# A change to a kernel

A Trainium2 kernel in Tile. Each change is traced through the code before it is run; then its result is given, and at the end why.

## The inputs

From the reference program:

~~~python
D_MODEL = 1024
BATCH = 1
SEQ = 1024
DEPTH = 1
N_MIXERS = 2
EXPAND = 2
D_INNER = EXPAND * D_MODEL
SSD_HEAD_DIM = 64
SSD_HEADS = D_INNER // SSD_HEAD_DIM
SSD_GROUPS = 8
SSD_STATE = 128
SSD_CONV = 5
SSD_CHUNK = 128
CONV_DIM = D_INNER + 2 * SSD_GROUPS * SSD_STATE
SSD_IN = D_INNER + CONV_DIM + 2 * SSD_HEADS
POOL_WINDOWS = (2, 4, 8, 16)
POOL_GROUPS = len(POOL_WINDOWS)
POOL_GROUP_DIM = D_INNER // POOL_GROUPS
POOL_IN = 2 * D_INNER
EPS = 1e-6
DT_MIN = 1e-3
DT_MAX = 1e-1
kernel_name = "bidir_ssd_pool_hybrid"
_drawn_inputs = setup_inputs
def setup_inputs(seed: int = 0) -> dict:
    key = jax.random.key(seed)
    ks = jax.random.split(key, 20)
    n_ssd = len(range(0, DEPTH, N_MIXERS))
    n_pool = DEPTH - n_ssd
    f32 = jnp.float32
    x = jax.random.normal(ks[0], (BATCH, SEQ, D_MODEL), f32)
    norm_w = 1.0 + 0.02 * jax.random.normal(ks[1], (DEPTH, D_MODEL), f32)
    ssd_w_in = jax.random.normal(ks[2], (n_ssd, D_MODEL, SSD_IN), f32) * D_MODEL ** -0.5
    ssd_conv_w = jax.random.normal(ks[3], (n_ssd, SSD_CONV, CONV_DIM), f32) * SSD_CONV ** -0.5
    ssd_conv_b = 0.02 * jax.random.normal(ks[4], (n_ssd, CONV_DIM), f32)
    dt0 = jnp.exp(jax.random.uniform(ks[5], (n_ssd, 2, SSD_HEADS), f32,
                                     math.log(DT_MIN), math.log(DT_MAX)))
    ssd_dt_bias = dt0 + jnp.log(-jnp.expm1(-dt0))
    ssd_a_log = jnp.log(jax.random.uniform(ks[6], (n_ssd, 2, SSD_HEADS), f32, 1.0, 16.0))
    ssd_d = 1.0 + 0.1 * jax.random.normal(ks[7], (n_ssd, SSD_HEADS), f32)
    ssd_norm_w = 1.0 + 0.02 * jax.random.normal(ks[8], (n_ssd, D_INNER), f32)
    ssd_w_out = jax.random.normal(ks[9], (n_ssd, D_INNER, D_MODEL), f32) * D_INNER ** -0.5
    pool_w_in = jax.random.normal(ks[10], (n_pool, D_MODEL, POOL_IN), f32) * D_MODEL ** -0.5
    pool_mix_w = jax.random.normal(ks[11], (n_pool, POOL_GROUPS, POOL_GROUP_DIM, POOL_GROUP_DIM),
                                   f32) * POOL_GROUP_DIM ** -0.5
    pool_scale = 1.0 + 0.1 * jax.random.normal(ks[12], (n_pool, D_INNER), f32)
    pool_w_out = jax.random.normal(ks[13], (n_pool, D_INNER, D_MODEL), f32) * D_INNER ** -0.5
    final_norm_w = 1.0 + 0.02 * jax.random.normal(ks[14], (D_MODEL,), f32)
    return {"x": x, "norm_w": norm_w,
            "ssd_w_in": ssd_w_in, "ssd_conv_w": ssd_conv_w, "ssd_conv_b": ssd_conv_b,
            "ssd_dt_bias": ssd_dt_bias, "ssd_a_log": ssd_a_log, "ssd_d": ssd_d,
            "ssd_norm_w": ssd_norm_w, "ssd_w_out": ssd_w_out,
            "pool_w_in": pool_w_in, "pool_mix_w": pool_mix_w, "pool_scale": pool_scale,
            "pool_w_out": pool_w_out, "final_norm_w": final_norm_w}
def setup_inputs(seed=0):
    import zlib
    import numpy as np
    out = dict(_drawn_inputs(seed))
    spreads = {}
    factors = {}
    for name, (base, spread) in spreads.items():
        noise = np.random.default_rng([zlib.crc32(name.encode()), seed]).standard_normal(out[name].shape)
        drawn = base * np.exp(spread * noise) if base else spread * noise
        out[name] = __import__('jax').numpy.asarray(drawn.astype(out[name].dtype))
    for name, factor in factors.items():
        out[name] = (out[name] * factor).astype(out[name].dtype)
    return out
~~~

## The kernel

This version passes the check below. Parts that the changes do not touch are left out, as marked.

~~~python
from contextlib import ExitStack
import concourse.bass as bass
import concourse.tile as tile
from concourse import bass_utils, mybir
from concourse.masks import make_identity
from concourse._compat import with_exitstack
F32 = mybir.dt.float32
R32 = mybir.dt.float32r
U32 = mybir.dt.uint32
AF = mybir.ActivationFunctionType
ALU = mybir.AluOpType
P = 128
L = 1024
DM = 1024
DI = 2048
NK = DM // P
NC = L // P
NG = 8
NH = 32
HG = NH // NG
HD = 64
CW = HG * HD
EPS = 1e-6
HP = 400
# ... lines 25 to 41 left out
):
    nc = tc.nc
    PSUM = bass.MemoryType.PSUM
    x = x[0]
    w_in = w_in[0].rearrange("(k p) n -> p k n", p=P)
    w_out = w_out[0].rearrange("(k p) n -> p k n", p=P)
    const = ctx.enter_context(tc.tile_pool(name="const", bufs=1))
    dram = ctx.enter_context(tc.tile_pool(name="dram", bufs=1, space=bass.MemoryType.DRAM))
    ps_ip = ctx.enter_context(tc.tile_pool(name="ps_ip", bufs=2, space=PSUM))
    ps_g = ctx.enter_context(tc.tile_pool(name="ps_g", bufs=2, space=PSUM))
    def pst(name):
        return ps_g.tile([P, 512], F32, tag="g", name=name)
    ident = const.tile([P, P], F32, name="ident")
    make_identity(nc, ident)
    neghalf = const.tile([P, 1], F32, name="neghalf")
    nc.vector.memset(neghalf, -0.5)
    dbc = const.tile([P, NH], F32, name="dbc")
    prm = const.tile([P, 216], F32, name="prm")
    trif = const.tile([P, P], F32, name="trif")
    rows_d = dram.tile([2 * NC * NH, P], F32, name="rows_d")
    y_d = dram.tile([DI, L], F32, name="y_d")
    xb_d = dram.tile([NG, L, 3 * P], F32, name="xb_d")
    bc_d = dram.tile([NG, 2, P, L], F32, name="bc_d")
    gate_d = dram.tile([NG, P, NC, CW], F32, name="gate_d")
    b12_d = dram.tile([2, P, 4 * 512], F32, name="b12_d")
    def rstd_of(pool, ss, n, eps, name):
        m = pool.tile([P, 1], F32, tag="m1", name=name + "m")
        nc.vector.tensor_scalar(out=m, in0=ss, scalar1=1.0 / n, scalar2=eps,
                                op0=ALU.mult, op1=ALU.add)
        r = pool.tile([P, 1], F32, tag="r1", name=name + "r")
        nc.gpsimd.tensor_tensor(out=r, in0=m, in1=neghalf, op=ALU.pow)
        return r
    tp = ctx.enter_context(tc.tile_pool(name="tp", bufs=4))
    ops = ctx.enter_context(tc.tile_pool(name="ops", bufs=4))
    wp = ctx.enter_context(tc.tile_pool(name="wp", bufs=10))
    c4 = ctx.enter_context(tc.tile_pool(name="c4", bufs=5))
    up = ctx.enter_context(tc.tile_pool(name="up", bufs=1, side="right"))
    main = ExitStack()
    dec = main.enter_context(tc.tile_pool(name="dec", bufs=1, side="right"))
    first = ExitStack()
    ps_x = first.enter_context(tc.tile_pool(name="ps_x", bufs=1, space=PSUM))
    tw = first.enter_context(tc.tile_pool(name="tw", bufs=1, side="right"))
    wb = ExitStack()
    wpb = wb.enter_context(tc.tile_pool(name="wpb", bufs=2))
    cfb = dec.tile([P, 2, NC, NH], F32, name="cfb")
    ecs = dec.tile([P, 2, NC, NH], F32, name="ecs")
    wdt = dec.tile([P, 2, NC, NH], F32, name="wdt")
    dcy = dec.tile([P, 2, NC, NH], F32, name="dcy")
    dtb = dec.tile([P, NC, NH], F32, name="dtb")
    WBUFS = {"h": 10, "l": 12}
    def big(name, shape=(P, L), dtype=F32):
        return c4.tile(list(shape), dtype, tag="c4", name=name)
    def small(part, name, shape=(P, 512)):
        return wp.tile(list(shape), F32, tag="w" + part, name=name, bufs=WBUFS[part])
    def wtile(part, name, shape=(P, 512)):
        return wp.tile(list(shape), R32, tag="w" + part, name=name, bufs=WBUFS[part])
    def ublock(pool, tag, name):
        return [pool.tile([P, 4, 512], R32, tag=tag + p, name=name + p) for p in "hl"]
    b11, b21, b22 = (ublock(up, n, n) for n in ("b11", "b21", "b22"))
    t1 = ublock(up, "v", "t1")
    t2, t3 = (ublock(tw, n, n) for n in ("t2", "t3"))
    b12 = ublock(tw, "t4", "b12")
    def split(src, hi, lo, pool_engine=False):
        nc.scalar.copy(hi, src)
        (nc.gpsimd if pool_engine else nc.vector).tensor_tensor(
            out=lo, in0=src, in1=hi.bitcast(F32), op=ALU.subtract)
    def z_products(pz, c, wz, m):
        tok = slice(c % 4 * P, (c % 4 + 1) * P)
        at = 0
        for k in range(NK):
            blk = ((b11, b12), (b21, b22))[k // 4][c // 4]
            uh, ul = (u_[:, k % 4, tok] for u_ in blk)
            hi, lo = wz[k]
            for a, b in ((uh, hi), (uh, lo), (ul, hi)):
                nc.tensor.matmul(pz[:, 0:m], a, b, start=at == 0, stop=at == 3 * NK - 1)
                at += 1
    def gate_of(gt, pzg):
        nc.scalar.activation(out=gt, in_=pzg, func=AF.Tanh, scale=0.5)
        nc.vector.scalar_tensor_tensor(out=gt, in0=gt, scalar=1.0, in1=pzg,
                                       op0=ALU.add, op1=ALU.mult)
    def every(it, n):
        for _ in range(n):
            next(it, None)
    def sm(name):
        return c4.tile([P, 2, NC, NH], F32, tag="c4", name=name)
    def load_params():
        pr = small("h", "pr", (P, 2, P))
        cwr = conv_w[0].rearrange("k (t p) -> (k t) p", p=P)
        nc.sync.dma_start(out=pr[:, 0, :], in_=cwr[0:128])
        nc.sync.dma_start(out=pr[0:32, 1, :], in_=cwr[128:160])
        nc.sync.dma_start(out=pr[32:64, 1, :], in_=conv_b[0].rearrange("(t p) -> t p", p=P))
        nc.sync.dma_start(out=pr[64:80, 1, :], in_=ssd_norm_w[0].rearrange("(t p) -> t p", p=P))
        pp = pst("pp")
        nc.tensor.transpose(out=pp[:, 0:128], in_=pr[:, 0, :], identity=ident)
        nc.tensor.transpose(out=pp[:, 128:208], in_=pr[0:80, 1, :], identity=ident[0:80, 0:80])
        nc.vector.tensor_scalar(out=prm[:, 0:192], in0=pp[:, 0:192], scalar1=0.5, scalar2=None,
                                op0=ALU.mult)
        nc.vector.tensor_copy(prm[:, 192:208], pp[:, 192:208])
        nc.sync.dma_start(out=dbc, in_=ssd_d.partition_broadcast(P))
        dtbias = tp.tile([P, 2, NH], F32, tag="dtbias", name="dtbias", bufs=1)
        nc.sync.dma_start(out=dtbias, in_=dt_bias.rearrange("o d h -> o (d h)").partition_broadcast(P))
        abc = tp.tile([P, 2, NH], F32, tag="abc", name="abc", bufs=1)
        nc.sync.dma_start(out=abc, in_=a_log.rearrange("o d h -> o (d h)").partition_broadcast(P))
        return dtbias, abc
    TILES = [0, 4, 1, 5, 2, 6, 3, 7]
    def load_x(t):
        xt = big(f"xt{t}")
        nc.sync.dma_start(out=xt, in_=x[t * P:(t + 1) * P, :])
        return xt
    def load_z0():
        m, at = CW + 2 * NH, []
        for i in range(2):
            raw = wpb.tile([P, 4, m], F32, tag="raw", name=f"wz0_{i}", padded_shape=[P, 4, 512])
            nc.sync.dma_start(out=raw[:, :, 0:CW], in_=w_in[:, 4 * i:4 * i + 4, 0:CW])
            nc.sync.dma_start(out=raw[:, :, CW:m], in_=w_in[:, 4 * i:4 * i + 4, DT0:DT0 + 2 * NH])
            for j in range(4):
                hi, lo = (wtile(p, f"wz0_{4 * i + j}{p}", (P, 512))[:, 0:m] for p in "hl")
                split(raw[:, j, :], hi, lo, pool_engine=j % 2 == 1)
                at.append((hi, lo))
        return at
    def to_cm(src, dst, tok, name):
        pu = pst(name)
        for k in range(4):
            nc.tensor.transpose(out=pu[:, k * P:(k + 1) * P], in_=src[:, k * P:(k + 1) * P],
                                identity=ident)
        split(pu.rearrange("p (k t) -> p k t", k=4), dst[0][:, :, tok], dst[1][:, :, tok])
    xts = {0: load_x(0)}
    nwb = big("nwb")
    nc.sync.dma_start(out=nwb, in_=norm_w.partition_broadcast(P))
    xts[4] = load_x(4)
    wz0 = load_z0()
    v = ecs
    for i, t in enumerate(TILES):
        if 2 <= i + 1 < NC:
            xts[TILES[i + 1]] = load_x(TILES[i + 1])
        u = xts[t]
        sq = ps_x.tile([P, L], F32, tag="x", name=f"sq{t}")
        ss = tp.tile([P, 1], F32, tag="ss", name=f"ss{t}")
        nc.scalar.activation(out=sq, in_=u, func=AF.Square, accum_out=ss)
        r = rstd_of(tp, ss, DM, EPS, f"x{t}")
        nc.vector.scalar_tensor_tensor(out=u, in0=u, scalar=r, in1=nwb,
                                       op0=ALU.mult, op1=ALU.mult)
# ... lines 184 to 188 left out
        if i % 2 == 1:
            c0 = t - 4
            ua, ub = xts.pop(c0), xts.pop(t)
            pz = ps_ip.tile([P, 2, 512], F32, tag="ip", name=f"pz0_{c0}")
# ... lines 193 to 214 left out
    def load_pair(cols, name):
        raw = wpb.tile([P, 2, NK, P], F32, tag="raw", name=name + "r")
# ... lines 217 to 221 left out
        def put(n, src, pool_engine):
            hi, lo = wtile("h", f"{name}{n}h"), wtile("l", f"{name}{n}l")
            split(src, hi, lo, pool_engine)
            w[n] = [x_.rearrange("p (k n) -> p k n", k=4) for x_ in (hi, lo)]
        def combine(n, a, b, op):
            s = small("l", f"{name}{n}")
            nc.gpsimd.tensor_tensor(out=s, in0=a, in1=b, op=op)
            return s
# ... lines 230 to 240 left out
    def product(ps, w, u_, fresh):
        hi, lo = w
        uh, ul = u_
        n = 0
        for k in range(4):
            for a, b in ((hi, uh), (hi, ul), (lo, uh)):
                nc.tensor.matmul(ps, a[:, k, :], b[:, k, :], start=fresh and n == 0, stop=n == 11,
                                 skip_group_check=True)
                n += 1
    turn = [0]
    def ptile(name, w):
        turn[0] += 1
        if turn[0] % 3 == 0:
            t_ = ps_x.tile([P, L], F32, tag="x", name=name)
        else:
            t_ = ps_ip.tile([P, L], F32, tag="ip", name=name)
        if turn[0] <= 3:
            for i in range(2):
                nc.tensor.matmul(t_[:, i * 512:(i + 1) * 512], w["a11"][0][:, 0, :], b11[0][:, 0, :],
                                 start=True, stop=True, skip_group_check=True)
        return t_
    def pair_products(w, name, late):
        c1 = ptile(name + "1", w)
        c11, c12 = c1[:, 0:512], c1[:, 512:1024]
        pw = pst(name + "w")
        product(c12, w["a11"], b11, True)
        with tc.high_priority(offset=HP):
            nc.scalar.copy(c11, c12)
        product(pw, w["s1"], t1, True)
        p5 = tw.tile([P, 512], F32, tag="p5", name=name + "p5")
        with tc.high_priority(offset=HP):
            nc.scalar.copy(p5, pw)
        product(c12, w["s2"], t2, False)
        product(c11, w["a12"], b21, False)
        late(0)
        c2 = ptile(name + "2", w)
        c21, c22 = c2[:, 0:512], c2[:, 512:1024]
        with tc.high_priority(offset=HP):
            nc.scalar.copy(c22, c12)
        product(c22, w["s3"], t3, False)
        product(c12, w["s4"], b22, False)
        with tc.high_priority(offset=HP):
            nc.scalar.copy(c21, c22)
        product(c21, w["a22"], t4, False)
        late(1)
        nc.vector.tensor_tensor(out=c12, in0=c12, in1=p5, op=ALU.add)
        return c1, c2, lambda: nc.vector.tensor_tensor(out=c22, in0=c22, in1=p5, op=ALU.add)
    def conv(ps, ct, name):
        def w(k):
            return prm[:, k * 32 + ct:k * 32 + ct + 1]
# ... lines 291 to 304 left out
    def keep_tm(acc, g, off, name):
        tm = big(name, (P, NC, P))
        for q in range(2):
            pt = pst(f"{name}p{q}")
            for k in range(4):
                nc.tensor.transpose(out=pt[:, k * P:(k + 1) * P],
                                    in_=acc[:, (4 * q + k) * P:(4 * q + k + 1) * P], identity=ident)
            nc.scalar.copy(tm[:, 4 * q:4 * q + 4], pt.rearrange("p (k n) -> p k n", k=4))
        nc.scalar.dma_start(out=xb_d[g].rearrange("(k p) c -> p k c", p=P)[:, :, off:off + P], in_=tm)
    def decays():
        tri = c4.tile([P, 2, P], F32, tag="c4", name="tri")
        ones, trib = tri[:, 0], tri[:, 1]
        nc.vector.memset(ones, 1.0)
        nc.gpsimd.affine_select(out=trif, in_=ones, compare_op=ALU.is_ge, fill=0.0,
                                base=0, pattern=[[1, P]], channel_multiplier=-1)
        nc.gpsimd.affine_select(out=trib, in_=ones, compare_op=ALU.is_ge, fill=0.0,
                                base=0, pattern=[[-1, P]], channel_multiplier=1)
        FULL = [P, 2, NC, NH]
        e = sm("e")
        nc.scalar.activation(out=e, in_=v, func=AF.Abs)
        nc.scalar.activation(out=e, in_=e, func=AF.Exp, scale=-1.0)
        s_ = sm("s_")
        nc.vector.tensor_scalar(out=s_, in0=e, scalar1=2.0, scalar2=None, op0=ALU.add)
        nc.vector.reciprocal(out=s_, in_=s_)
        nc.vector.tensor_tensor(out=s_, in0=s_, in1=e, op=ALU.mult)
        q_ = sm("q_")
        nc.vector.tensor_tensor(out=q_, in0=s_, in1=s_, op=ALU.mult)
        nc.vector.tensor_scalar(out=e, in0=q_, scalar1=1.0 / 17, scalar2=None, op0=ALU.mult)
        for k in range(7, 0, -1):
            nc.vector.scalar_tensor_tensor(out=e, in0=e, scalar=1.0 / (2 * k + 1), in1=q_,
                                           op0=ALU.add, op1=ALU.mult)
        nc.vector.scalar_tensor_tensor(out=e, in0=e, scalar=1.0, in1=s_, op0=ALU.add, op1=ALU.mult)
        nc.vector.tensor_scalar(out=s_, in0=v, scalar1=0.0, scalar2=None, op0=ALU.max)
        dt = sm("dt")
        nc.vector.scalar_tensor_tensor(out=dt, in0=e, scalar=2.0, in1=s_, op0=ALU.mult, op1=ALU.add)
        nc.vector.tensor_copy(dtb, dt[:, 1])
        far = sm("far")
        nc.vector.tensor_scalar(out=far, in0=v, scalar1=-18.0, scalar2=None, op0=ALU.is_lt)
        nc.vector.tensor_scalar(out=e, in0=dt, scalar1=1e-12, scalar2=None, op0=ALU.max)
        nc.scalar.activation(out=e, in_=e, func=AF.Ln)
        nc.vector.copy_predicated(e, far.bitcast(U32), v)
        nc.scalar.activation(out=abc, in_=abc, func=AF.Exp)
        nc.vector.tensor_scalar(out=abc, in0=abc, scalar1=-1.0, scalar2=None, op0=ALU.mult)
        nc.vector.tensor_tensor(out=dt, in0=dt, in1=abc.unsqueeze(2).broadcast_to(FULL), op=ALU.mult)
        pa = pst("pa")
        pt = pst("pt")
        nc.tensor.matmul(pa[:, 0:256], trif, dt[:, 0], start=True, stop=True)
        nc.tensor.matmul(pa[:, 256:512], trib, dt[:, 1], start=True, stop=True)
        nc.tensor.matmul(pt, ones, dt, start=True, stop=True)
        acs = sm("acs")
        flat = "p d c h -> p (d c h)"
        acsf = acs.rearrange(flat)
        nc.vector.tensor_copy(acsf, pa)
        nc.scalar.activation(out=ecs.rearrange(flat), in_=pa, func=AF.Exp)
        nc.scalar.activation(out=dcy.rearrange(flat), in_=pt, func=AF.Exp)
        nc.vector.tensor_tensor(out=cfb, in0=e, in1=acs, op=ALU.subtract)
        nc.vector.tensor_tensor(out=wdt.rearrange(flat), in0=pt, in1=cfb.rearrange(flat), op=ALU.add)
        nc.vector.tensor_tensor(out=cfb[:, 1], in0=cfb[:, 1], in1=cfb[:, 0], op=ALU.subtract)
        nc.scalar.activation(out=wdt, in_=wdt, func=AF.Exp)
        par = pst("par")
        for b in range(4):
            nc.tensor.transpose(out=par[:, b * P:(b + 1) * P], in_=acsf[:, b * P:(b + 1) * P],
                                identity=ident)
        rws = c4.tile([P, 4, P], F32, tag="c4", name="rws")
        nc.vector.tensor_copy(rws.rearrange("p b l -> p (b l)"), par)
        nc.sync.dma_start(out=rows_d.rearrange("(b p) l -> p b l", p=P), in_=rws)
        return rows_d.rearrange("(d c h) l -> d c h l", d=2, c=NC)
    def load_z(g):
        at = []
        for i in range(2):
            raw = wp2.tile([P, 4, CW], F32, tag="raw", name=f"wz{g}_{i}")
            nc.sync.dma_start(out=raw, in_=w_in[:, 4 * i:4 * i + 4, g * CW:(g + 1) * CW])
            for j in range(2):
                hi, lo = (wtile(p, f"wz{g}_{2 * i + j}{p}", (P, 2, CW)) for p in "hl")
                split(raw[:, 2 * j:2 * j + 2], hi, lo)
                at += [(hi[:, n], lo[:, n]) for n in range(2)]
        return at
    pairs = [(g, nm) for g in range(NG) for nm in ("BC", "x")]
    def load_unit1(g, nm):
        col = X0 + g * CW
        return load_pair((B0 + g * P, C0 + g * P) if nm == "BC" else (col, col + P), f"w{nm}{g}")
    w = load_unit1(*pairs[0])
    t4 = ublock(tw, "t4", "t4")
    for k in range(4):
        d1, d2 = small("h", f"d1_{k}"), small("l", f"d2_{k}")
        nc.gpsimd.tensor_tensor(out=d1, in0=b21[0][:, k].bitcast(F32), in1=t2[0][:, k].bitcast(F32),
                                op=ALU.subtract)
        nc.gpsimd.tensor_tensor(out=d2, in0=b21[1][:, k].bitcast(F32), in1=t2[1][:, k].bitcast(F32),
                                op=ALU.subtract)
        nc.gpsimd.tensor_tensor(out=d1, in0=d1, in1=d2, op=ALU.add)
        split(d1, t4[0][:, k], t4[1][:, k])
    left = []
    def late(i):
        if left:
            left.pop(0)()
    def keep(acc, g, nm, i):
        def do():
            if nm == "x":
                keep_tm(acc, g, i * P, f"x{i}t_{g}")
            else:
                nc.scalar.dma_start(out=bc_d[g, i], in_=acc)
                if i == 0:
                    keep_tm(acc, g, CW, f"Bt_{g}")
        return do
    for n, (g, nm) in enumerate(pairs):
        nxt = load_unit1(*pairs[n + 1]) if n + 1 < len(pairs) else None
        if nxt is None:
            wb.close()
            wp2 = ctx.enter_context(tc.tile_pool(name="wp2", bufs=2))
        c1, c2, join = pair_products(w, f"{nm}{g}", late)
        if n == 0:
            rows_v = decays()
        if nxt is None:
            b12 = ublock(up, "v", "b12b")
            for i, part in enumerate(b12):
                nc.sync.dma_start(out=part.rearrange("p k t -> p (k t)").bitcast(F32), in_=b12_d[i])
            wz1 = load_z(1)
        w = nxt
        for i, p_ in enumerate((c1, c2)):
            if i:
                join()
            acc = conv(p_, 2 * g + i if nm == "x" else 16 + 8 * i + g, f"{nm}{i}_{g}")
            left.append(keep(acc, g, nm, i))
    late(0)
    late(1)
    first.close()
    bp = main.enter_context(tc.tile_pool(name="bp", bufs=2))
    ps_h = ctx.enter_context(tc.tile_pool(name="ps_h", bufs=2, space=PSUM))
    sp = main.enter_context(tc.tile_pool(name="sp", bufs=2, side="right"))
    def psh(name):
        return ps_h.tile([P, 512], F32, tag="h", name=name)
    def z_stream(nxt):
        for g in range(1, NG):
            w, nxt = nxt, None
            for c0 in (0, 4):
                gt = big(f"gate{g}_{c0}", (P, 4, CW))
                pz = ps_ip.tile([P, 4, CW], F32, tag="ip", name=f"pz{g}_{c0}")
                for c in range(c0, c0 + 4):
                    if c == 5 and g < NG - 1:
                        nxt = load_z(g + 1)
                    z_products(pz[:, c % 4], c, w, CW)
                    if c % 4 == 3:
                        gate_of(gt, pz)
                        nc.gpsimd.dma_start(out=gate_d[g, :, c0:c0 + 4], in_=gt)
                    yield
    def bc4(ap, n):
        return ap.unsqueeze(2).broadcast_to([P, HG, n])
    def h4(ap):
        return ap.rearrange("p (h q) -> p h q", h=HG)
    def hsl(g, h):
        return slice(g * HG + h, g * HG + h + 1)
    def update(g, d, c, prev, ps, name):
        tag, bufs = ("pf", 2) if d == 0 else ("pb", 8)
        st = sp.tile([P, CW], F32, tag=tag, name=name, bufs=bufs)
        if prev is None:
            nc.scalar.copy(st, ps[:, 0:CW])
        else:
            nc.vector.tensor_tensor(out=h4(st), in0=h4(prev),
                                    in1=bc4(dcy[:, d, c, g * HG:(g + 1) * HG], HD), op=ALU.mult)
            nc.vector.tensor_tensor(out=st, in0=st, in1=ps[:, 0:CW], op=ALU.add)
        return st
    def state(g, d, c, xb, name):
        xw = sp.tile([P, CW], F32, tag="xw", name="xw" + name, bufs=2)
        nc.gpsimd.tensor_tensor(out=h4(xw), in0=h4(xb[:, 0:CW]),
                                in1=bc4(wdt[:, d, c, g * HG:(g + 1) * HG], HD), op=ALU.mult)
        ps = psh("s" + name)
        nc.tensor.matmul(ps[:, 0:CW], xb[:, CW:CW + P], xw, start=True, stop=True)
        return ps
    def ssd_units(g):
        xbs, pbs, mts = {}, {NC - 1: None}, {}
        bt, ct = (bp.tile([P, L], F32, tag=t_, name=f"{t_}{g}") for t_ in ("bt", "ct"))
        for i, t_ in enumerate((bt, ct)):
            nc.sync.dma_start(out=t_, in_=bc_d[g, i])
        def token_major(c):
            xbs[c] = sp.tile([P, 3 * P], F32, tag="xb", name=f"xb{g}_{c}", bufs=8)
            nc.sync.dma_start(out=xbs[c], in_=xb_d[g, c * P:(c + 1) * P, :])
        def mix(c):
            tok = slice(c * P, (c + 1) * P)
            fb = sp.tile([P, 2, HG, P], F32, tag="fb", name=f"fb{g}_{c}")
            for d in range(2):
                src = rows_v[d, c, g * HG:(g + 1) * HG, :].rearrange("h l -> (h l)")
                nc.sync.dma_start(out=fb[:, d].rearrange("p h l -> p (h l)"),
                                  in_=src.unsqueeze(0).partition_broadcast(P))
            ef = fb[:, 1]
            for h in range(HG):
                nc.scalar.activation(out=ef[:, h], in_=ef[:, h], func=AF.Identity,
                                     bias=cfb[:, 1, c, hsl(g, h)])
            nc.vector.copy_predicated(ef, trif.bitcast(U32).unsqueeze(1).broadcast_to([P, HG, P]),
                                      fb[:, 0])
            for h in range(HG):
                nc.scalar.activation(out=ef[:, h], in_=ef[:, h], func=AF.Exp,
                                     bias=cfb[:, 0, c, hsl(g, h)])
            pcb = pst(f"pcb{g}_{c}")
            nc.tensor.matmul(pcb[:, 0:P], bt[:, tok], ct[:, tok], start=True, stop=True)
            mt = sp.tile([P, HG, P], F32, tag="mt", name=f"mt{g}_{c}")
            nc.vector.tensor_tensor(out=mt, in0=ef,
                                    in1=pcb[:, 0:P].unsqueeze(1).broadcast_to([P, HG, P]),
                                    op=ALU.mult)
            cbd = tp.tile([P, 1], F32, tag="cbd", name=f"cbd{g}_{c}")
            nc.vector.scalar_tensor_tensor(out=pcb[:, P:2 * P], in0=pcb[:, 0:P], scalar=1.0, in1=ident,
                                           op0=ALU.mult, op1=ALU.mult, accum_out=cbd)
            coef = tp.tile([P, HG], F32, tag="coef", name=f"coef{g}_{c}")
            nc.vector.scalar_tensor_tensor(out=coef, in0=dtb[:, c, g * HG:(g + 1) * HG], scalar=cbd,
                                           in1=dbc[:, g * HG:(g + 1) * HG],
                                           op0=ALU.mult, op1=ALU.add)
            mts[c] = mt, coef
        def store(c, y):
            yt = sp.tile([P, CW // 32, 32], F32, tag="yt", name=f"yt{g}_{c}", bufs=1)
            nc.vector.transpose(yt.rearrange("p b i -> p (b i)"), y)
            yg = y_d[g * CW:(g + 1) * CW, c * P:(c + 1) * P]
            yg = yg.rearrange("(b j) (a i) -> a j b i", j=32, i=32)
            for a in range(4):
                nc.sync.dma_start(out=yg[a], in_=yt[32 * a:32 * a + 32])
# ... lines 518 to 527 left out
        for c in range(NC):
            tok = slice(c * P, (c + 1) * P)
            xb = xbs.pop(c)
            gt = sp.tile([P, CW], F32, tag="gate", name=f"gt{g}_{c}")
            nc.sync.dma_start(out=gt, in_=gate_d[g, :, c])
            if c < NC - 1:
                mix(c + 1)
            mt, coef = mts.pop(c)
            pyo = None
            if pf is not None or pbs[c] is not None:
                pyo = psh(f"pyo{g}_{c}")
                for d, st in ((0, pf), (1, pbs[c])):
                    if st is not None:
                        nc.tensor.matmul(pyo[:, d * CW:(d + 1) * CW], ct[:, tok], st,
                                         start=True, stop=True)
            pyd = pst(f"pyd{g}_{c}")
            y = sp.tile([P, CW], F32, tag="y", name=f"y{g}_{c}")
            for h in range(HG):
                cs = slice(h * HD, (h + 1) * HD)
                nc.tensor.matmul(pyd[:, cs], mt[:, h, :], xb[:, cs], start=True, stop=True)
            for h in range(HG):
                cs = slice(h * HD, (h + 1) * HD)
                nc.vector.scalar_tensor_tensor(out=y[:, cs], in0=xb[:, cs], scalar=coef[:, h:h + 1],
                                               in1=pyd[:, cs], op0=ALU.mult, op1=ALU.add)
            for d, st in ((0, pf), (1, pbs[c])):
                if st is None:
                    continue
                yo = sp.tile([P, CW], F32, tag="yo", name=f"yo{d}{g}_{c}")
                for h in range(HG):
                    cs = slice(h * HD, (h + 1) * HD)
                    nc.scalar.activation(out=yo[:, cs], in_=pyo[:, d * CW + h * HD:d * CW + (h + 1) * HD],
                                         func=AF.Copy, scale=ecs[:, d, c, hsl(g, h)])
                nc.vector.tensor_tensor(out=y, in0=y, in1=yo, op=ALU.add)
            if c < NC - 1:
                ps = state(g, 0, c, xb, f"f{g}_{c}")
                pf = update(g, 0, c, pf, ps, f"pf{g}_{c}")
            nc.gpsimd.tensor_tensor(out=y, in0=y, in1=gt, op=ALU.mult)
            ss = tp.tile([P, 1], F32, tag="ss", name=f"ys{g}_{c}")
            nc.scalar.activation(out=pyd[:, CW:2 * CW], in_=y, func=AF.Square, accum_out=ss)
            r = rstd_of(tp, ss, CW, 4 * EPS, f"y{g}_{c}")
            nc.scalar.activation(out=y, in_=y, func=AF.Copy, scale=r)
            if c > 0:
                store(c - 1, done)
            done = y
            if c == NC - 1:
                store(c, done)
            yield
    NO = DI // P // 2
    h_d = dram.tile([L, DM], F32, name="h_d")
    y_v = y_d.rearrange("(k p) l -> p k l", p=P)
    def load_wo(tiles, half, k):
        raw = wp2.tile([P, DM], F32, tag="raw", name=f"wo{half}{k}")
        nc.sync.dma_start(out=raw, in_=w_out[:, half * NO + k, :])
        sc = prm[:, 192 + half * NO + k:193 + half * NO + k]
        hi, lo = (w_[:, k % 2, :] for w_ in tiles)
        nc.scalar.activation(out=hi, in_=raw, func=AF.Copy, scale=sc)
        nc.vector.scalar_tensor_tensor(out=lo, in0=raw, scalar=sc, in1=hi.bitcast(F32),
                                       op0=ALU.mult, op1=ALU.subtract)
        return hi, lo
    def wo_tiles(pool, half, i):
        tag = ("b11", "b21", "b22", "v")[i]
        return [pool.tile([P, 2, DM], R32, tag=tag + p, name=f"wo{half}{p}{i}") for p in "hl"]
    def out_prep(half, t):
        tok = slice(t * P, (t + 1) * P)
        yt = big(f"yt{half}{t}", (P, NO, P))
        nc.sync.dma_start(out=yt, in_=y_v[:, half * NO:(half + 1) * NO, tok])
        h = big(f"h{half}{t}")
        nc.sync.dma_start(out=h, in_=(x if half == 0 else h_d)[tok, :])
        yh, yl = [], []
        for q in range(2):
            hi, lo = (wtile(p, f"y{p}{half}{t}{q}", (P, 4, P)) for p in "hl")
            split(yt[:, 4 * q:4 * q + 4], hi, lo)
            yh += [hi[:, k] for k in range(4)]
            yl += [lo[:, k] for k in range(4)]
        return h, yh, yl
    def out_unit(half, t, wo, prep, nxt):
        h, yh, yl = prep
        tok = slice(t * P, (t + 1) * P)
        last = half == 1 and t == NC - 1
        cols = [slice(0, 512), slice(512, 1024)]
        ka = [(k, a) for k in range(NO) for a in range(3)]
        if last:
            cols[1:] = [slice(512, 768), slice(768, 1024)]
            steps = [(k, a, i) for i in range(3) for k, a in ka]
            pos = [pst(f"po{i}")[:, 0:cs.stop - cs.start] for i, cs in enumerate(cols)]
        else:
            po = ps_ip.tile([P, DM], F32, tag="ip", name=f"po{half}{t}")
            pos = [po[:, cs] for cs in cols]
            steps = [(k, a, i) for k, a in ka for i in range(2)]
        nprep = None
        for j, (k, a, i) in enumerate(steps):
            if j == len(steps) // 2 and nxt is not None:
                nprep = out_prep(*nxt)
            l_ = (yh, yh, yl)[a][k]
            r_ = wo[k][(0, 1, 0)[a]]
            nc.tensor.matmul(pos[i], l_, r_[:, cols[i]],
                             start=k == 0 and a == 0, stop=k == NO - 1 and a == 2)
            if half == 0 and j % 12 == 11 and j < 47:
                yield
        if half == 0:
            nc.vector.tensor_tensor(out=h, in0=po, in1=h, op=ALU.add)
            nc.sync.dma_start(out=h_d[tok, :], in_=h)
            return nprep
        parts = list(zip(cols, pos)) if last else [(slice(0, DM), po)]
        ss = ops.tile([P, 3], F32, tag="ss", name=f"oss{t}")
        for i, (cs, pi) in enumerate(parts):
            nc.vector.tensor_tensor(out=h[:, cs], in0=pi, in1=h[:, cs], op=ALU.add)
            nc.scalar.activation(out=pi, in_=h[:, cs], func=AF.Square, accum_out=ss[:, i:i + 1])
            if last:
                nc.vector.tensor_tensor(out=h[:, cs], in0=h[:, cs], in1=fnw[:, cs], op=ALU.mult)
            if i:
                nc.vector.tensor_tensor(out=ss[:, 0:1], in0=ss[:, 0:1], in1=ss[:, i:i + 1],
                                        op=ALU.add)
        r = rstd_of(ops, ss[:, 0:1], DM, EPS, f"o{t}")
        if last:
            nc.vector.tensor_scalar(out=h[:, 0:512], in0=h[:, 0:512], scalar1=r, scalar2=None,
                                    op0=ALU.mult)
            nc.scalar.activation(out=h[:, 512:1024], in_=h[:, 512:1024], func=AF.Copy, scale=r)
            for cs in (slice(0, 512), slice(512, 1024)):
                nc.sync.dma_start(out=out[tok, cs], in_=h[:, cs])
        else:
            nc.vector.scalar_tensor_tensor(out=h, in0=h, scalar=r, in1=fnw,
                                           op0=ALU.mult, op1=ALU.mult)
            nc.sync.dma_start(out=out[tok, :], in_=h)
        return nprep
    def finish(work):
        while True:
            try:
                next(work)
            except StopIteration as end:
                return end.value
    FIRST = 5
    wo1, preps = [], []
    def fills():
        yield from z_stream(wz1)
        for k in range(NO):
            if k % 2 == 0:
                tiles = wo_tiles(up, 0, k // 2)
            wo1.append(load_wo(tiles, 0, k))
        prep = out_prep(0, 0)
        for t in range(NC):
            prep = yield from out_unit(0, t, wo1, prep, (0, t + 1) if t < NC - 1 else (1, 0))
            preps.append(prep)
            yield
    stream = fills()
    AT = (2, 6, 8, 9, 10, 11, 12, 13, 14, 15)
    every(stream, 3)
    for g in range(NG):
        work = ssd_units(g)
        for i in range(2 * NC):
            next(work)
            if len(preps) < FIRST:
                every(stream, AT.count(i))
        next(work, None)
    while len(preps) < FIRST:
        next(stream)
    main.close()
    op2 = ctx.enter_context(tc.tile_pool(name="op2", bufs=1))
    fnw = op2.tile([P, DM], F32, name="fnw")
    nc.sync.dma_start(out=fnw, in_=final_norm_w.rearrange("(o d) -> o d", o=1).partition_broadcast(P))
    wo2 = []
    for t in range(FIRST, NC):
        while len(preps) < t + 1:
            next(stream)
        for _ in range(3):
            if len(wo2) == NO:
                break
            if len(wo2) % 2 == 0:
                tiles = wo_tiles(op2, 1, len(wo2) // 2)
            wo2.append(load_wo(tiles, 1, len(wo2)))
    prep = preps[-1]
    for t in range(NC):
        prep = finish(out_unit(1, t, wo2, prep, (1, t + 1) if t < NC - 1 else None))
_INS = ["x", "norm_w", "ssd_w_in", "ssd_conv_w", "ssd_conv_b", "ssd_dt_bias", "ssd_a_log", "ssd_d",
        "ssd_norm_w", "ssd_w_out", "final_norm_w"]
_OUTS = [((1024, 1024), "float32")]
def kernel(**inputs):
    import numpy as _np
    import concourse.bacc as _bacc
    import concourse.tile as _tile
    from concourse import mybir as _mybir
    from concourse.bass_utils import run_bass_kernel_spmd as _run
    nc = _bacc.Bacc("TRN2", target_bir_lowering=False, num_devices=1)
    arrays, args = {}, []
    for name in _INS:
        a = _np.ascontiguousarray(inputs[name])
        arrays[f"in_{name}_dram"] = a
        args.append(nc.dram_tensor(f"in_{name}_dram", a.shape, _mybir.dt.from_np(a.dtype),
                                   kind="ExternalInput").ap())
    for i, (shape, dtype) in enumerate(_OUTS):
        dt = _mybir.dt.from_np(_np.dtype(dtype))
        args.append(nc.dram_tensor(f"out_{i}_dram", shape, dt, kind="ExternalOutput").ap())
# ... lines 720 to 725 left out
~~~

## The check

Each version is built for the chip and then run in the instruction-level simulator with its race detector on. The run must end, and the outputs must be finite and agree with the reference within bounds. A version can fail by a data race, a semaphore race, a deadlock, NaN or inf, wrong values, a read of memory that it has not written, or a refusal by the build. The simulator fills memory that was never written with NaN and refuses most reads of bytes that still belong to an earlier tile. Tile gives a tile its slot at its first write; tiles of one tag take their slots in the order in which the code first writes them, while other ready work may be reordered; a deadlock over slots is found when the kernel is built.

## Change 1, to the kernel above

~~~diff
--- before.py
+++ after.py
@@ -47,8 +47,9 @@
     w_out = w_out[0].rearrange("(k p) n -> p k n", p=P)
     const = ctx.enter_context(tc.tile_pool(name="const", bufs=1))
     dram = ctx.enter_context(tc.tile_pool(name="dram", bufs=1, space=bass.MemoryType.DRAM))
-    ps_ip = ctx.enter_context(tc.tile_pool(name="ps_ip", bufs=2, space=PSUM))
-    ps_g = ctx.enter_context(tc.tile_pool(name="ps_g", bufs=2, space=PSUM))
+    first = ExitStack()
+    ps_g = first.enter_context(tc.tile_pool(name="ps_g", bufs=2, space=PSUM))
+    ps_ip = first.enter_context(tc.tile_pool(name="ps_ip", bufs=2, space=PSUM))
     def pst(name):
         return ps_g.tile([P, 512], F32, tag="g", name=name)
     ident = const.tile([P, P], F32, name="ident")
@@ -78,7 +79,6 @@
     up = ctx.enter_context(tc.tile_pool(name="up", bufs=1, side="right"))
     main = ExitStack()
     dec = main.enter_context(tc.tile_pool(name="dec", bufs=1, side="right"))
-    first = ExitStack()
     ps_x = first.enter_context(tc.tile_pool(name="ps_x", bufs=1, space=PSUM))
     tw = first.enter_context(tc.tile_pool(name="tw", bufs=1, side="right"))
     wb = ExitStack()
@@ -88,7 +88,7 @@
     wdt = dec.tile([P, 2, NC, NH], F32, name="wdt")
     dcy = dec.tile([P, 2, NC, NH], F32, name="dcy")
     dtb = dec.tile([P, NC, NH], F32, name="dtb")
-    WBUFS = {"h": 10, "l": 12}
+    WBUFS = {"h": 9, "l": 12}
     def big(name, shape=(P, L), dtype=F32):
         return c4.tile(list(shape), dtype, tag="c4", name=name)
     def small(part, name, shape=(P, 512)):
@@ -119,6 +119,18 @@
         nc.scalar.activation(out=gt, in_=pzg, func=AF.Tanh, scale=0.5)
         nc.vector.scalar_tensor_tensor(out=gt, in0=gt, scalar=1.0, in1=pzg,
                                        op0=ALU.add, op1=ALU.mult)
+    def z_group(g, w, bank, room, nxt=None):
+        for c0 in range(0, NC, 2):
+            gt = room(f"gate{g}_{c0}", (P, 2, CW))
+            pz = bank(f"pz{g}_{c0}").rearrange("p (i n) -> p i n", i=2)
+            for c in (c0, c0 + 1):
+                z_products(pz[:, c % 2], c, w, CW)
+                if c % 2:
+                    gate_of(gt, pz)
+                    nc.gpsimd.dma_start(out=gate_d[g, :, c0:c0 + 2], in_=gt)
+                if c == NC // 2 and nxt is not None:
+                    nxt()
+                yield
     def every(it, n):
         for _ in range(n):
             next(it, None)
@@ -145,7 +157,9 @@
         return dtbias, abc
     TILES = [0, 4, 1, 5, 2, 6, 3, 7]
     def load_x(t):
-        xt = big(f"xt{t}")
+        if t == 2:
+            xts["pair"] = wpb.tile([P, 2, DM], F32, tag="raw", name="xt26")
+        xt = xts["pair"][:, t // 4] if t in (2, 6) else big(f"xt{t}")
         nc.sync.dma_start(out=xt, in_=x[t * P:(t + 1) * P, :])
         return xt
     def load_z0():
@@ -159,13 +173,24 @@
                 split(raw[:, j, :], hi, lo, pool_engine=j % 2 == 1)
                 at.append((hi, lo))
         return at
+    def load_z(g, pool, shape):
+        at = []
+        for i in range(2):
+            raw = pool.tile([P, 4, CW], F32, tag="raw", name=f"wz{g}_{i}", padded_shape=shape)
+            nc.sync.dma_start(out=raw, in_=w_in[:, 4 * i:4 * i + 4, g * CW:(g + 1) * CW])
+            for j in range(2):
+                hi, lo = (wtile(p, f"wz{g}_{2 * i + j}{p}", (P, 2, CW)) for p in "hl")
+                split(raw[:, 2 * j:2 * j + 2], hi, lo)
+                at += [(hi[:, n], lo[:, n]) for n in range(2)]
+        return at
     def to_cm(src, dst, tok, name):
         pu = pst(name)
         for k in range(4):
             nc.tensor.transpose(out=pu[:, k * P:(k + 1) * P], in_=src[:, k * P:(k + 1) * P],
                                 identity=ident)
         split(pu.rearrange("p (k t) -> p k t", k=4), dst[0][:, :, tok], dst[1][:, :, tok])
-    xts = {0: load_x(0)}
+    xts = {}
+    xts[0] = load_x(0)
     nwb = big("nwb")
     nc.sync.dma_start(out=nwb, in_=norm_w.partition_broadcast(P))
     xts[4] = load_x(4)
@@ -359,7 +384,6 @@
         nc.scalar.activation(out=dcy.rearrange(flat), in_=pt, func=AF.Exp)
         nc.vector.tensor_tensor(out=cfb, in0=e, in1=acs, op=ALU.subtract)
         nc.vector.tensor_tensor(out=wdt.rearrange(flat), in0=pt, in1=cfb.rearrange(flat), op=ALU.add)
-        nc.vector.tensor_tensor(out=cfb[:, 1], in0=cfb[:, 1], in1=cfb[:, 0], op=ALU.subtract)
         nc.scalar.activation(out=wdt, in_=wdt, func=AF.Exp)
         par = pst("par")
         for b in range(4):
@@ -369,16 +393,9 @@
         nc.vector.tensor_copy(rws.rearrange("p b l -> p (b l)"), par)
         nc.sync.dma_start(out=rows_d.rearrange("(b p) l -> p b l", p=P), in_=rws)
         return rows_d.rearrange("(d c h) l -> d c h l", d=2, c=NC)
-    def load_z(g):
-        at = []
-        for i in range(2):
-            raw = wp2.tile([P, 4, CW], F32, tag="raw", name=f"wz{g}_{i}")
-            nc.sync.dma_start(out=raw, in_=w_in[:, 4 * i:4 * i + 4, g * CW:(g + 1) * CW])
-            for j in range(2):
-                hi, lo = (wtile(p, f"wz{g}_{2 * i + j}{p}", (P, 2, CW)) for p in "hl")
-                split(raw[:, 2 * j:2 * j + 2], hi, lo)
-                at += [(hi[:, n], lo[:, n]) for n in range(2)]
-        return at
+    for _ in z_group(1, load_z(1, wpb, (P, 4, 512)), pst, lambda n, sh: small("h", n, sh)):
+        pass
+    rows_v = decays()
     pairs = [(g, nm) for g in range(NG) for nm in ("BC", "x")]
     def load_unit1(g, nm):
         col = X0 + g * CW
@@ -412,13 +429,11 @@
             wb.close()
             wp2 = ctx.enter_context(tc.tile_pool(name="wp2", bufs=2))
         c1, c2, join = pair_products(w, f"{nm}{g}", late)
-        if n == 0:
-            rows_v = decays()
         if nxt is None:
             b12 = ublock(up, "v", "b12b")
             for i, part in enumerate(b12):
                 nc.sync.dma_start(out=part.rearrange("p k t -> p (k t)").bitcast(F32), in_=b12_d[i])
-            wz1 = load_z(1)
+            wz2 = load_z(2, wp2, (P, 4, CW))
         w = nxt
         for i, p_ in enumerate((c1, c2)):
             if i:
@@ -429,24 +444,13 @@
     late(1)
     first.close()
     bp = main.enter_context(tc.tile_pool(name="bp", bufs=2))
-    ps_h = ctx.enter_context(tc.tile_pool(name="ps_h", bufs=2, space=PSUM))
+    ps_z = ctx.enter_context(tc.tile_pool(name="ps_z", bufs=3, space=PSUM))
+    ps_h = main.enter_context(tc.tile_pool(name="ps_h", bufs=5, space=PSUM))
+    def psz(name):
+        return ps_z.tile([P, 512], F32, tag="z", name=name)
     sp = main.enter_context(tc.tile_pool(name="sp", bufs=2, side="right"))
     def psh(name):
         return ps_h.tile([P, 512], F32, tag="h", name=name)
-    def z_stream(nxt):
-        for g in range(1, NG):
-            w, nxt = nxt, None
-            for c0 in (0, 4):
-                gt = big(f"gate{g}_{c0}", (P, 4, CW))
-                pz = ps_ip.tile([P, 4, CW], F32, tag="ip", name=f"pz{g}_{c0}")
-                for c in range(c0, c0 + 4):
-                    if c == 5 and g < NG - 1:
-                        nxt = load_z(g + 1)
-                    z_products(pz[:, c % 4], c, w, CW)
-                    if c % 4 == 3:
-                        gate_of(gt, pz)
-                        nc.gpsimd.dma_start(out=gate_d[g, :, c0:c0 + 4], in_=gt)
-                    yield
     def bc4(ap, n):
         return ap.unsqueeze(2).broadcast_to([P, HG, n])
     def h4(ap):
@@ -464,7 +468,7 @@
             nc.vector.tensor_tensor(out=st, in0=st, in1=ps[:, 0:CW], op=ALU.add)
         return st
     def state(g, d, c, xb, name):
-        xw = sp.tile([P, CW], F32, tag="xw", name="xw" + name, bufs=2)
+        xw = sp.tile([P, CW], F32, tag="xw", name="xw" + name, bufs=3)
         nc.gpsimd.tensor_tensor(out=h4(xw), in0=h4(xb[:, 0:CW]),
                                 in1=bc4(wdt[:, d, c, g * HG:(g + 1) * HG], HD), op=ALU.mult)
         ps = psh("s" + name)
@@ -486,15 +490,13 @@
                 nc.sync.dma_start(out=fb[:, d].rearrange("p h l -> p (h l)"),
                                   in_=src.unsqueeze(0).partition_broadcast(P))
             ef = fb[:, 1]
-            for h in range(HG):
-                nc.scalar.activation(out=ef[:, h], in_=ef[:, h], func=AF.Identity,
-                                     bias=cfb[:, 1, c, hsl(g, h)])
+            for d in range(2):
+                for h in range(HG):
+                    nc.scalar.activation(out=fb[:, d, h], in_=fb[:, d, h], func=AF.Exp,
+                                         bias=cfb[:, d, c, hsl(g, h)])
             nc.vector.copy_predicated(ef, trif.bitcast(U32).unsqueeze(1).broadcast_to([P, HG, P]),
                                       fb[:, 0])
-            for h in range(HG):
-                nc.scalar.activation(out=ef[:, h], in_=ef[:, h], func=AF.Exp,
-                                     bias=cfb[:, 0, c, hsl(g, h)])
-            pcb = pst(f"pcb{g}_{c}")
+            pcb = psh(f"pcb{g}_{c}")
             nc.tensor.matmul(pcb[:, 0:P], bt[:, tok], ct[:, tok], start=True, stop=True)
             mt = sp.tile([P, HG, P], F32, tag="mt", name=f"mt{g}_{c}")
             nc.vector.tensor_tensor(out=mt, in0=ef,
@@ -540,7 +542,7 @@
                     if st is not None:
                         nc.tensor.matmul(pyo[:, d * CW:(d + 1) * CW], ct[:, tok], st,
                                          start=True, stop=True)
-            pyd = pst(f"pyd{g}_{c}")
+            pyd = psh(f"pyd{g}_{c}")
             y = sp.tile([P, CW], F32, tag="y", name=f"y{g}_{c}")
             for h in range(HG):
                 cs = slice(h * HD, (h + 1) * HD)
@@ -561,9 +563,10 @@
             if c < NC - 1:
                 ps = state(g, 0, c, xb, f"f{g}_{c}")
                 pf = update(g, 0, c, pf, ps, f"pf{g}_{c}")
-            nc.gpsimd.tensor_tensor(out=y, in0=y, in1=gt, op=ALU.mult)
+            nc.vector.tensor_tensor(out=y, in0=y, in1=gt, op=ALU.mult)
             ss = tp.tile([P, 1], F32, tag="ss", name=f"ys{g}_{c}")
-            nc.scalar.activation(out=pyd[:, CW:2 * CW], in_=y, func=AF.Square, accum_out=ss)
+            junk = sp.tile([P, CW], F32, tag="junk", name=f"sq{g}_{c}", bufs=1)
+            nc.scalar.activation(out=junk, in_=y, func=AF.Square, accum_out=ss)
             r = rstd_of(tp, ss, CW, 4 * EPS, f"y{g}_{c}")
             nc.scalar.activation(out=y, in_=y, func=AF.Copy, scale=r)
             if c > 0:
@@ -600,6 +603,9 @@
             yh += [hi[:, k] for k in range(4)]
             yl += [lo[:, k] for k in range(4)]
         return h, yh, yl
+    ps_o = []
+    def obank(half):
+        return psz if half == 0 else lambda name: ps_o[0].tile([P, 512], F32, tag="o", name=name)
     def out_unit(half, t, wo, prep, nxt):
         h, yh, yl = prep
         tok = slice(t * P, (t + 1) * P)
@@ -609,10 +615,9 @@
         if last:
             cols[1:] = [slice(512, 768), slice(768, 1024)]
             steps = [(k, a, i) for i in range(3) for k, a in ka]
-            pos = [pst(f"po{i}")[:, 0:cs.stop - cs.start] for i, cs in enumerate(cols)]
+            pos = [obank(half)(f"po{i}")[:, 0:cs.stop - cs.start] for i, cs in enumerate(cols)]
         else:
-            po = ps_ip.tile([P, DM], F32, tag="ip", name=f"po{half}{t}")
-            pos = [po[:, cs] for cs in cols]
+            pos = [obank(half)(f"po{half}{t}_{i}") for i in range(2)]
             steps = [(k, a, i) for k, a in ka for i in range(2)]
         nprep = None
         for j, (k, a, i) in enumerate(steps):
@@ -625,10 +630,11 @@
             if half == 0 and j % 12 == 11 and j < 47:
                 yield
         if half == 0:
-            nc.vector.tensor_tensor(out=h, in0=po, in1=h, op=ALU.add)
+            for cs, pi in zip(cols, pos):
+                nc.vector.tensor_tensor(out=h[:, cs], in0=pi, in1=h[:, cs], op=ALU.add)
             nc.sync.dma_start(out=h_d[tok, :], in_=h)
             return nprep
-        parts = list(zip(cols, pos)) if last else [(slice(0, DM), po)]
+        parts = list(zip(cols, pos))
         ss = ops.tile([P, 3], F32, tag="ss", name=f"oss{t}")
         for i, (cs, pi) in enumerate(parts):
             nc.vector.tensor_tensor(out=h[:, cs], in0=pi, in1=h[:, cs], op=ALU.add)
@@ -656,11 +662,23 @@
                 next(work)
             except StopIteration as end:
                 return end.value
-    FIRST = 5
+    FIRST = 7
     wo1, preps = [], []
     def fills():
-        yield from z_stream(wz1)
-        for k in range(NO):
+        w = {2: wz2}
+        def more(g):
+            def do():
+                if g < NG - 1:
+                    w[g + 1] = load_z(g + 1, wp2, (P, 4, CW))
+                else:
+                    for k in range(4):
+                        if k % 2 == 0:
+                            tiles = wo_tiles(up, 0, k // 2)
+                        wo1.append(load_wo(tiles, 0, k))
+            return do
+        for g in range(2, NG):
+            yield from z_group(g, w.pop(g), psz, big, more(g))
+        for k in range(4, NO):
             if k % 2 == 0:
                 tiles = wo_tiles(up, 0, k // 2)
             wo1.append(load_wo(tiles, 0, k))
@@ -670,7 +688,7 @@
             preps.append(prep)
             yield
     stream = fills()
-    AT = (2, 6, 8, 9, 10, 11, 12, 13, 14, 15)
+    AT = (2, 5, 8, 9, 10, 11, 12, 13, 14, 15)
     every(stream, 3)
     for g in range(NG):
         work = ssd_units(g)
@@ -689,13 +707,14 @@
     for t in range(FIRST, NC):
         while len(preps) < t + 1:
             next(stream)
-        for _ in range(3):
+        for _ in range(NO):
             if len(wo2) == NO:
                 break
             if len(wo2) % 2 == 0:
                 tiles = wo_tiles(op2, 1, len(wo2) // 2)
             wo2.append(load_wo(tiles, 1, len(wo2)))
     prep = preps[-1]
+    ps_o.append(ctx.enter_context(tc.tile_pool(name="ps_o", bufs=5, space=PSUM)))
     for t in range(NC):
         prep = finish(out_unit(1, t, wo2, prep, (1, t + 1) if t < NC - 1 else None))
 _INS = ["x", "norm_w", "ssd_w_in", "ssd_conv_w", "ssd_conv_b", "ssd_dt_bias", "ssd_a_log", "ssd_d",
~~~

### Trace

1. The hunks, in the diff's order.
 - `first` moves up, and `ps_g` and `ps_ip` move into it; `ps_x` and `tw` stay in it.
 - `WBUFS["h"]` goes 10 to 9.
 - `z_group` replaces `z_stream`: two chunks per bank, gate tiles `[P, 2, CW]`.
 - `load_x` puts x tiles 2 and 6 in one "raw" tile; `load_z` takes a pool and padding.
 - `decays` loses the `cfb[:, 1]` subtraction, and runs after group 1's gates and before the pairs; `wz2` replaces `wz1`.
 - PSUM in the second phase: `ps_z` 3 banks, `ps_h` 5; later `ps_o` 5.
 - `xw` has 3 buffers; `mix` exponentiates both directions and then selects; `pcb` and `pyd` come from `psh`.
 - The gate product moves to VectorE, and the squares go to `junk`.
 - `out_unit` uses single banks; `FIRST` 7, `fills` with `more`, `AT`, and the `wo2` loop change.

2. PSUM space. First phase: `ps_g` 2 + `ps_ip` 2 x 2 + `ps_x` 2 = 8 banks. After `first.close()`: 3 + 5 = 8. After `main.close()`: 3 + 5 for `ps_o` = 8. `ps_z` is opened on `ctx` before `ps_h` on `main`, so closing `main` leaves the lower pool. The printed uses of `pst` after `first.close()` have become `psh` or `obank`. Space and stack order agree.

3. Does `z_group` lose an accumulation when two chunks share a bank? For c=0, 24 matmuls go to `pz[:, 0]`, 256 columns, starting with `start=at == 0`. For c=1 another 24 go to `pz[:, 1]`, and their start clears the bank's bits. The Trainium skill's PSUM page says bits are cleared, not data, and chunk 0 has no matmul left by then. The last trip, c=6 and 7, is alike. The bank survives intact.

4. Are the gates written before they are read? `gate_d[1]` is filled before the pairs. Groups 2 to 7 take 8 yields each. Three yields come first, then ten per SSD group: before group 2 there are 23 against 8 needed, before group 7 there are 73 against 48. Each gate DMA precedes its yield. The program order is enough.

5. `load_x(2)` runs at i=3 and creates `xts["pair"]`; `load_x(6)` runs at i=4 and finds it. `xts = {}` now precedes `load_x(0)`. The tile has 2 x 1024 fp32, 8192 bytes, the same as the padded raw tile of 4 x 512. It needs the slot of `wz0_0`, whose reads are the splits issued earlier. No cycle appears.

6. Do 9 "h" buffers block? `wz0` takes 8. Group 1's `load_z` takes 4, with one gate at a time behind them. In the second phase a group holds 4 and the next 4, total 8, and `out_prep` takes 2 each. For the pairs, the names a11, a12, a22 and s1 to s4 suggest 7, and `load_pair` is partly left out; 7 fit in 9, and the next pair's writes can wait for products that need no further slot of this tag. The four `d1` tiles are each released after a split. The printed lines show no circular wait.

7. `more(7)` loads output weights into tags b11 and b21 after `z_products` of c=4. Chunks 4 to 7 select index `c // 4` = 1, which is `b12` and `b22`. The last reads of `b11` and `b21` were at c=3. Tags b22 and v are touched only at k=4 and up, after the group ends. In `do`, k=0 binds `tiles` first. These overwrites come late enough.

8. Moved `decays`: it reads `v`, `abc`, `trif` and its own c4 tiles. Five c4 slots hold tri, e, s_, q_, dt; `far` takes q_'s after its last read, `acs` takes s_'s. `b12` in `z_group(1)` is the original block, and `t4` of the same tag is first written later. The SBUF sum in the second phase: "h" gives back 2048 bytes, `xw` adds 1024 and `junk` adds 1024, net zero.

9. `out_unit`, half 0: two `psz` tiles out of 3, `pos[i]` 512 columns, both added to `h` by slice. Half 1: two or three tiles out of 5; `parts` matches `cols`, and `ss[:, 0:1]` gathers `ss[:, i:i+1]`. With `FIRST` 7 the remaining trip t=7 draws the eighth prep and loads all eight `wo2`. The gate product on VectorE has SBUF operands only. `pyd` no longer gets a write from ScalarE. Nothing fails.

10. The select in `mix`. Before, `ef` got bias `cfb[:, 1] - cfb[:, 0]`, then the forward rows were copied where `trif` is 1, and only then came one Exp with `cfb[:, 0]`. Now Exp runs on all of `fb[:, d]` with `cfb[:, d]`. Are the kept values the same? With l >= s, `trif` is 1 and the value is exp(acs_f[l] - acs_f[s] + log dt[s]); otherwise the backward one. Algebraically these match the old ones, and their exponents are not large.

11. What happens in the elements that are not kept? `acs` forward is a prefix sum of negative dt·A, so for l < s the exponent acs_f[l] - acs_f[s] is positive: the sum of dt·|A| over tokens l+1 to s. Backward, a suffix sum, the same holds for l > s. Extreme trip: l=0, s=127, 127 terms. By the inputs, A is up to 16, dt0 up to 0.1, and the projected part of `v` has a spread near 1 (unit-RMS u, weights scaled by D_MODEL ** -0.5). Over 64 head and direction draws one with dt0 near 0.08 and A near 14 is expected; softplus over the spread raises mean dt to about 0.12. Then 127 x 0.12 x 14 is about 213. Fp32 exp overflows above about 88.7, and log dt takes off only a few units. Even dt 0.08 with A=10 gives about 100. So the ACTIVATE writes +inf into `fb`.

12. Does the inf reach the output? `copy_predicated` replaces the inf in `ef` for l > s with the forward value, and `fb[:, 0]` for l < s is not selected. `mt` reads only `ef`, which is then finite, with no 0 x inf product. The output would stay finite and right. But inf is written on the way by ScalarE, and `copy_predicated` takes `fb[:, 0]` holding it as an operand. The old order, select first and Exp after, kept every exponent bounded. The check names NaN or inf as a failure; whether its test looks at dead intermediate elements is not shown in the code.

13. Weighing: slots, banks, gate order and block reuse all close in steps 2 to 9. The only printed break is the unmasked Exp in `mix`, met on every schedule for strongly decaying heads. The forecast is inf on the way, in the first SSD groups, with the remaining doubt being that masked elements might be tolerated, in which case the values come out right.

Verdict before the run: it produces NaN or inf (chance of passing: 36 in 100).

### Result

The version produced NaN or inf.

~~~text
NonfiniteError: dt.float32@fb0_0_4059_set+256:[[1024, 128], [1, 128]]_acted has 612 nonfinite elements, 3.7353515625%
~~~

## Trying a fix

Steps 10 and 11 found it. The message is the forward Exp of `mix(0)` in group 0: in `fb0_0`, offset 256 with row step 1024 is direction 0, head 2, with 612 of 128 x 128 elements nonfinite. A repair must bias both directions, select, then exponentiate.

~~~diff
--- before.py
+++ after.py
@@ -493,8 +493,9 @@
             for d in range(2):
                 for h in range(HG):
-                    nc.scalar.activation(out=fb[:, d, h], in_=fb[:, d, h], func=AF.Exp,
+                    nc.scalar.activation(out=fb[:, d, h], in_=fb[:, d, h], func=AF.Identity,
                                          bias=cfb[:, d, c, hsl(g, h)])
             nc.vector.copy_predicated(ef, trif.bitcast(U32).unsqueeze(1).broadcast_to([P, HG, P]),
                                       fb[:, 0])
+            nc.scalar.activation(out=ef, in_=ef, func=AF.Exp)
             pcb = psh(f"pcb{g}_{c}")
             nc.tensor.matmul(pcb[:, 0:P], bt[:, tok], ct[:, tok], start=True, stop=True)
~~~

Identity writes only finite sums, the select drops the growing exponents, and one Exp over `ef` sees the bounded ones. `cfb[:, 1]` stays unsubtracted, which matches the per-direction bias. No tile, bank or buffer is added; `mix` gains one ScalarE instruction. The remaining risk is a fault later in the run that the early stop hid, such as the new PSUM pools or the late weight loads; steps 2, 4 and 7 speak against it. Chance of passing: 85 in 100.

The patched version passed the check.

The run confirms that the select before Exp passes the simulator's check; the patched version was not run on a chip. The patch cures the fault for the check, at the price of one more ScalarE instruction per `mix`, and keeps the dropped subtraction out. "A repair must bias both directions" is too strong: the kernel before the change biased only the backward one before the select.

## Why change 1 failed

The rule is the check's own: an inf that a ScalarE ACTIVATE writes, as this Exp does, is a failure, even in an element that is dropped later. The kernel before the change was protected by its order: `copy_predicated` picked the decaying exponent and only then came Exp. By the code, the forward inf is never selected and a backward inf would be overwritten before `mt` is formed, so the result on a chip would be unharmed; not run.

On a chip. Only the checker objects to this; by the code and the pages no harm to the result on a chip follows (not run).

The trace in hindsight. The forecast was right, and step 11 decided it. Its claim that a strongly decaying head is drawn was an estimate; the run confirms that a head overflows, not the figure of 213. Step 12 left open whether dead elements count; the message settles that they do. Step 6 rested partly on the left-out lines of `load_pair`. The patched version keeps nine "h" buffers and passes, which settles that doubt for the build and the simulator.

To carry over. When a change moves an Exp ahead of the select that masks its argument, work out the exponent on the discarded side at the largest distance: this check counts an inf there even though the select drops it.
